# Final RMS norm reworked: gain applied before the root is known, last scaling split between ScalarE and VectorE, one fill matmul count changed

A Trainium2 kernel in raw Bass, reviewed for correctness before it was run.

## The reference

~~~python
import math
import jax, jax.numpy as jnp
from jax import lax
import numpy as np
D_MODEL = 1024
BATCH = 1
SEQ = 256
DEPTH = 2
CHUNK = 64
N_MIXERS = 2
N_POOL_LAYERS = (DEPTH + 1) // 2
N_ATTN_LAYERS = DEPTH // 2
RMS_EPS = 1e-6
POOL_WINDOWS = (2, 4, 8, 16)
POOL_GROUPS = len(POOL_WINDOWS)
POOL_GW = D_MODEL // POOL_GROUPS
N_HEADS = 8
HEAD_DIM = 64
D_ATTN = N_HEADS * 2 * HEAD_DIM
Q_BLOCK = 128
ATTN_SCALE = HEAD_DIM ** -0.5
SUBLN_EPS = 1e-5
NEG_INF = -1e30
N_GROUPS = 4
EXPERTS_PER_GROUP = 8
N_EXPERTS = N_GROUPS * EXPERTS_PER_GROUP
TOP_K = 2
D_EXPERT = 512
DISPATCH_BLOCK = 256
kernel_name = "hybrid_pool_diffattn_hiermoe"
def rms_norm(x, g, eps=RMS_EPS):
    xf = x.astype(jnp.float32)
    y = xf * lax.rsqrt(jnp.mean(xf * xf, axis=-1, keepdims=True) + eps)
    return (y * g.astype(jnp.float32)).astype(x.dtype)
def alibi_slopes(n_heads):
    return jnp.array([2.0 ** (-8.0 * (h + 1) / n_heads) for h in range(n_heads)], dtype=jnp.float32)
def pool_mixer(h, w, scale):
    B, S, D = h.shape
    hf = h.astype(jnp.float32)
    outs = []
    for gi, win in enumerate(POOL_WINDOWS):
        hg = hf[..., gi * POOL_GW:(gi + 1) * POOL_GW]
        cs = jnp.cumsum(hg, axis=1)
        lagged = jnp.pad(cs[:, :-win], ((0, 0), (win, 0), (0, 0)))
        cnt = jnp.minimum(jnp.arange(S) + 1, win).astype(jnp.float32)
        mix = (cs - lagged) / cnt[None, :, None] - hg
        outs.append(jnp.einsum('bsc,cd->bsd', mix.astype(h.dtype), w[gi]))
    return jnp.concatenate(outs, axis=-1) * scale
def diff_attention(h, wq, wk, wv, wo, lq1, lk1, lq2, lk2, subln_g, layer_idx):
    B, S, _ = h.shape
    nb = S // Q_BLOCK
    q = (h @ wq).reshape(B, S, N_HEADS, 2, HEAD_DIM)
    k = (h @ wk).reshape(B, S, N_HEADS, 2, HEAD_DIM)
    v = (h @ wv).reshape(B, S, N_HEADS, 2 * HEAD_DIM)
    lam_init = 0.8 - 0.6 * math.exp(-0.3 * layer_idx)
    f32 = jnp.float32
    lam = (jnp.exp(jnp.sum(lq1.astype(f32) * lk1.astype(f32)))
           - jnp.exp(jnp.sum(lq2.astype(f32) * lk2.astype(f32))) + lam_init)
    slopes = alibi_slopes(N_HEADS)
    sk = jnp.arange(S)
    k_chunk = sk // CHUNK
    q_blocks = q.reshape(B, nb, Q_BLOCK, N_HEADS, 2, HEAD_DIM).transpose(1, 0, 2, 3, 4, 5)
    def one_block(args):
        qb, bi = args
        tq = bi * Q_BLOCK + jnp.arange(Q_BLOCK)
        s = jnp.einsum('bqhcd,bkhcd->bhcqk', qb, k).astype(f32) * ATTN_SCALE
        dist = jnp.abs(tq[:, None] - sk[None, :]).astype(f32)
        allowed = k_chunk[None, :] <= (tq // CHUNK)[:, None]
        bias = jnp.where(allowed[None], -slopes[:, None, None] * dist[None], NEG_INF)
        p = jax.nn.softmax(s + bias[None, :, None], axis=-1)
        a = (p[:, :, 0] - lam * p[:, :, 1]).astype(v.dtype)
        return jnp.einsum('bhqk,bkhe->bqhe', a, v)
    o = lax.map(one_block, (q_blocks, jnp.arange(nb)))
    o = o.transpose(1, 0, 2, 3, 4).reshape(B, S, N_HEADS, 2 * HEAD_DIM)
    o = rms_norm(o, subln_g, SUBLN_EPS) * (1.0 - lam_init)
    return o.reshape(B, S, D_ATTN) @ wo
def hier_moe(h, wg, bg, we, be, w1, w3, w2):
    B, S, D = h.shape
    N = B * S
    xf = h.reshape(N, D)
    f32 = jnp.float32
    g_prob = jax.nn.softmax((xf @ wg).astype(f32) + bg.astype(f32), axis=-1)
    g_p, g_idx = lax.top_k(g_prob, 1)
    e_logits = ((xf @ we).astype(f32) + be.astype(f32)).reshape(N, N_GROUPS, EXPERTS_PER_GROUP)
    e_in = jnp.take_along_axis(e_logits, g_idx[:, :, None], axis=1)[:, 0]
    top_v, top_i = lax.top_k(e_in, TOP_K)
    gate = g_p * jax.nn.softmax(top_v, axis=-1)
    e_flat = (g_idx * EXPERTS_PER_GROUP + top_i).reshape(-1)
    tok_flat = jnp.repeat(jnp.arange(N), TOP_K)
    w_flat = gate.reshape(-1)
    NK = N * TOP_K
    order = jnp.argsort(e_flat)
    e_sorted = e_flat[order]
    tok_sorted = tok_flat[order]
    w_sorted = w_flat[order]
    counts = jnp.bincount(e_flat, length=N_EXPERTS)
    padded = ((counts + DISPATCH_BLOCK - 1) // DISPATCH_BLOCK) * DISPATCH_BLOCK
    pad_end = jnp.cumsum(padded)
    pad_start = pad_end - padded
    off_start = jnp.cumsum(counts) - counts
    dest = pad_start[e_sorted] + jnp.arange(NK) - off_start[e_sorted]
    n_slots = NK + N_EXPERTS * DISPATCH_BLOCK
    n_blocks = n_slots // DISPATCH_BLOCK
    slot_tok = jnp.zeros((n_slots,), jnp.int32).at[dest].set(tok_sorted)
    slot_w = jnp.zeros((n_slots,), h.dtype).at[dest].set(w_sorted.astype(h.dtype))
    block_expert = jnp.minimum(
        jnp.searchsorted(pad_end, jnp.arange(n_blocks) * DISPATCH_BLOCK, side='right'),
        N_EXPERTS - 1)
    xs = xf[slot_tok].reshape(n_blocks, DISPATCH_BLOCK, D)
    def expert_block(args):
        xb, e = args
        a = jax.nn.silu(xb @ w1[e]) * (xb @ w3[e])
        return a @ w2[e]
    ys = lax.map(expert_block, (xs, block_expert)).reshape(n_slots, D)
    y = jnp.zeros((N, D), h.dtype).at[slot_tok].add(ys * slot_w[:, None])
    return y.reshape(B, S, D)
def setup_inputs(seed: int = 0) -> dict:
    key = jax.random.key(seed)
    ks = jax.random.split(key, 24)
    f32 = jnp.float32
    D = D_MODEL
    def nrm(k, shape, scale):
        return jax.random.normal(k, shape, f32) * scale
    return {
        "x": nrm(ks[0], (BATCH, SEQ, D), 1.0),
        "norm_mix_g": 1.0 + nrm(ks[1], (DEPTH, D), 0.02),
        "norm_ffn_g": 1.0 + nrm(ks[2], (DEPTH, D), 0.02),
        "pool_w": nrm(ks[3], (N_POOL_LAYERS, POOL_GROUPS, POOL_GW, POOL_GW), POOL_GW ** -0.5),
        "pool_scale": 1.0 + nrm(ks[4], (N_POOL_LAYERS, D), 0.02),
        "attn_wq": nrm(ks[5], (N_ATTN_LAYERS, D, D_ATTN), D ** -0.5),
        "attn_wk": nrm(ks[6], (N_ATTN_LAYERS, D, D_ATTN), D ** -0.5),
        "attn_wv": nrm(ks[7], (N_ATTN_LAYERS, D, D_ATTN), D ** -0.5),
        "attn_wo": nrm(ks[8], (N_ATTN_LAYERS, D_ATTN, D), D_ATTN ** -0.5),
        "attn_lq1": nrm(ks[9], (N_ATTN_LAYERS, HEAD_DIM), 0.1),
        "attn_lk1": nrm(ks[10], (N_ATTN_LAYERS, HEAD_DIM), 0.1),
        "attn_lq2": nrm(ks[11], (N_ATTN_LAYERS, HEAD_DIM), 0.1),
        "attn_lk2": nrm(ks[12], (N_ATTN_LAYERS, HEAD_DIM), 0.1),
        "attn_subln_g": 1.0 + nrm(ks[13], (N_ATTN_LAYERS, 2 * HEAD_DIM), 0.02),
        "moe_wg": nrm(ks[14], (DEPTH, D, N_GROUPS), D ** -0.5),
        "moe_bg": nrm(ks[15], (DEPTH, N_GROUPS), 0.01),
        "moe_we": nrm(ks[16], (DEPTH, D, N_EXPERTS), D ** -0.5),
        "moe_be": nrm(ks[17], (DEPTH, N_EXPERTS), 0.01),
        "moe_w1": nrm(ks[18], (DEPTH, N_EXPERTS, D, D_EXPERT), D ** -0.5),
        "moe_w3": nrm(ks[19], (DEPTH, N_EXPERTS, D, D_EXPERT), D ** -0.5),
        "moe_w2": nrm(ks[20], (DEPTH, N_EXPERTS, D_EXPERT, D), D_EXPERT ** -0.5),
        "final_g": 1.0 + nrm(ks[21], (D,), 0.02),
    }
def reference(x, norm_mix_g, norm_ffn_g, pool_w, pool_scale, attn_wq, attn_wk, attn_wv, attn_wo,
              attn_lq1, attn_lk1, attn_lq2, attn_lk2, attn_subln_g, moe_wg, moe_bg, moe_we, moe_be,
              moe_w1, moe_w3, moe_w2, final_g):
    for i in range(DEPTH):
        h = rms_norm(x, norm_mix_g[i])
        j = i // N_MIXERS
        if i % N_MIXERS == 0:
            x = x + pool_mixer(h, pool_w[j], pool_scale[j])
        else:
            x = x + diff_attention(h, attn_wq[j], attn_wk[j], attn_wv[j], attn_wo[j],
                                   attn_lq1[j], attn_lk1[j], attn_lq2[j], attn_lk2[j],
                                   attn_subln_g[j], i)
        h = rms_norm(x, norm_ffn_g[i])
        x = x + hier_moe(h, moe_wg[i], moe_bg[i], moe_we[i], moe_be[i],
                         moe_w1[i], moe_w3[i], moe_w2[i])
    return rms_norm(x, final_g)
_drawn_inputs = setup_inputs
def setup_inputs(seed=0):
    import zlib
    import numpy as np
    out = dict(_drawn_inputs(seed))
    spreads = {}
    factors = {'attn_lq1': 5.111,
     'attn_lk1': 8.0,
     'attn_subln_g': 10.373,
     'moe_bg': 9.282,
     'moe_be': 3.298,
     'final_g': 7.547,
     'attn_lq2': 8.0,
     'attn_lk2': 8.0}
    for name, (base, spread) in spreads.items():
        noise = np.random.default_rng([zlib.crc32(name.encode()), seed]).standard_normal(out[name].shape)
        drawn = base * np.exp(spread * noise) if base else spread * noise
        out[name] = __import__('jax').numpy.asarray(drawn.astype(out[name].dtype))
    for name, factor in factors.items():
        out[name] = (out[name] * factor).astype(out[name].dtype)
    return out
~~~

## The kernel before

This version passed the check below.

Parts that the change does not touch are left out, as marked.

~~~python
import math
from contextlib import ExitStack
import numpy as np
import concourse.bass as bass
from concourse import mybir
F32 = mybir.dt.float32
I32 = mybir.dt.int32
ALU = mybir.AluOpType
ACT = mybir.ActivationFunctionType
AX = mybir.AxisListType.X
P = 128
S, D = 256, 1024
TH = S // P
KT = D // P
NH, HD = 8, 64
NG, EPG = 4, 8
NE = NG * EPG
F = 512
JT = F // P
SB = 32
NB = 2
CAP = SB * NB
PASSES = S // CAP
E4 = P // SB
GPB = 8
BODY = GPB * E4
ITERS = NE // BODY
LONG = (0, 2)
KPR = KT // E4
NGRP = NE // E4
ACC = 4
RING = 8
CH = 4096
CPE = 3
ACH = 8
WINDOWS = (2, 4, 8, 16)
RMS_EPS, SUB_EPS = 1e-6, 1e-5
BIG = 1024.0
PEN = 1e30
LAM_INIT = 0.8 - 0.6 * math.exp(-0.3)
LW = P + S
NR = NG + NE
assert GPB % 2 == 0 and NGRP % 2 == 0
assert (CPE * NE) % RING == 0 and ACH % RING == 0 and (CPE * BODY) % RING == 0
C_ID, C_U, C_ONE, C_DIST = 0, P, 2 * P, 3 * P
C_IOTA = C_DIST + LW
C_PLACE = C_IOTA + CAP
C_GROUP = C_PLACE + NE
C_BAND = C_GROUP + NE
BW = S + P
C_ALL = C_BAND + len(WINDOWS) * BW
FILL_LAST = 1
FILL_NEXT = 3
# ... lines 54 to 73 left out
def build(nc, x, norm_mix_g, norm_ffn_g, pool_w, pool_scale, wq, wk, wv, wo, lq1, lk1, lq2, lk2, subln_g,
          moe_wg, moe_bg, moe_we, moe_be, moe_w1, moe_w3, moe_w2, final_g, consts, out):
    with ExitStack() as ctx:
        def sb(name, shape, dt=F32):
            return ctx.enter_context(nc.sbuf_tensor(name, shape, dt))
        def sem(name):
            return ctx.enter_context(nc.semaphore(name))
# ... lines 81 to 96 left out
        R = sb("R", [P, TH, NE + E4])
        W = sb("W", [P, TH, NE])
        A = sb("A", [P, TH, NE])
# ... lines 100 to 135 left out
        ps = ctx.enter_context(nc.psum_tensor("ps", [P, 8, 512], F32))
# ... lines 137 to 139 left out
        FIRST = (5, 7, 4, 6)
        EARLY = (0, 1, 2, 3)
        LOGITS, RANKS = (5, 7), (6, 5)
# ... lines 143 to 189 left out
        STEPS = ("onehot", "gated", "xg", "xgc", "gu", "exp", "den", "sig", "gh", "act", "actT", "y", "yc_v", "yc_a",
# ... lines 191 to 203 left out
        EARLY_C, ASIDE_C = RING + CPE - 1, CPE - 1
        SPARE_C, FILL_C, LATE_C = 2 * CPE - 1, RING + 2 * CPE - 1, 3 * CPE - 1
        LAST_C = CPE * (NE - 1)
# ... lines 207 to 217 left out
        def _(sp):
# ... lines 219 to 223 left out
            def load_half(layer, c, half, signal):
                cols = slice(2048 * half, 2048 * half + 2048)
                sp.dma_start(ring[:, c % RING, cols], chunk_parts(layer, c // CPE, c % CPE)[:, cols]).then_inc(signal, 16)
            def row(dst, src):
                return sp.dma_start(dst, src.to_broadcast([P] + list(src.shape[1:])))
# ... lines 229 to 245 left out
            for layer in range(2):
                if layer == 1:
                    sp.dma_start(spare[:, :], chunk_parts(1, 1, CPE - 1)).then_inc(s_spare, 16)
                for slot in range(RING):
# ... lines 250 to 254 left out
                    if layer == 1:
                        sp.wait_ge(*attn_used[slot])
                    c = slot + RING if layer == 1 and slot in (ASIDE_C, SPARE_C) else slot
                    load(slot, chunk_parts(layer, c // CPE, c % CPE), loaded[slot])
                if layer == 1:
# ... lines 260 to 266 left out
                for c in range(RING, steady):
                    if layer == 1 and c == LATE_C:
                        sp.wait_ge(s_half, 1)
                        load_half(1, c, 0, loaded[c % RING])
                        load_half(1, c + 1, 0, s_early)
                    elif layer == 1 and c == LATE_C + 1:
                        sp.wait_ge(used[1], NE + 1)
                        load_half(1, c, 1, loaded[c % RING])
                    elif c == LAST_C:
                        sp.wait_ge(used[(c - RING) % CPE], layer * NE + (c - RING) // CPE + 1)
                        load_half(layer, c, 0, s_first)
# ... lines 278 to 282 left out
                        load_half(layer, c + 2, 0, s_fill)
                        load_half(layer, c + 2, 1, loaded[(c + 2) % RING])
                    elif c < LAST_C and (layer == 0 or c not in (EARLY_C, FILL_C)):
                        stream(ITERS - 1, c)
                if layer == 1:
                    row(gain[:, :], final_g.rearrange("(a d) -> a d", a=1)).then_inc(gain_in, 16)
                fb = more[layer]
                sp.wait_ge(s_route, layer + 1)
                most = sp.value_load(cnt[0:1, NE + NGRP:NE + NGRP + 1], min_val=0, max_val=S)
                with sp.If(most > CAP):
                    sp.wait_ge(main["y"], NE * (layer + 1))
                    with sp.Fori(0, PASSES - 1) as m:
                        with sp.If(most > CAP * m + CAP):
                            with sp.Fori(0, NE) as e:
                                n = m * NE + e
                                for j in range(CPE):
                                    load(j, chunk_parts(layer, e, j), fb[f"wl{j}"])
                                sp.wait_ge(fb["y"], n + 1)
                                sp.sem_inc(fb["passed"], 1)
                if layer == 0:
                    for c in range(ACH):
                        e, j = divmod(CPE * NE - RING + c, CPE)
                        sp.wait_ge(used[j], e + 1)
                        load(c, attn_parts(c), loaded[c])
                    for i, w in enumerate((lq1, lk1, lq2, lk2)):
                        row(lam4[:, i, :], w[0:1, :]).then_inc(s_lam, 16)
                    row(subg[:, :], subln_g[0:1, :]).then_inc(s_lam, 16)
            for t in range(TH):
                for i in range(2):
                    sp.wait_ge(s_h, 2 + 2 * t + i + 1)
                    cols = slice(512 * i, 512 * (i + 1))
                    sp.dma_start(out[0, t * P:(t + 1) * P, cols], h_sb[:, t, cols]).then_inc(s_out, 16)
            sp.wait_ge(s_out, 64)
        @block.gpsimd
        def _(pool):
            pool.wait_ge(s_wraw, 32)
            for layer in range(2):
                pool.tensor_copy(wr[:, layer, :, 0:NG], wg_raw[:, layer, :].rearrange("p (k n) -> p k n", k=KT)).then_inc(s_wr, 1)
                pool.tensor_copy(wr[:, layer, :, NG:NR], we_raw[:, layer, :].rearrange("p (k n) -> p k n", k=KT)).then_inc(s_wr, 1)
        @block.tensor
        def _(pe):
            def transposes(number, t):
                pe.wait_ge(s_x2, 2 * number + t + 1)
                if number == 1:
                    pe.wait_ge(s_xa, t + 1)
                for k in range(KT):
                    mm = pe.transpose(ps[:, 2 * t + k // 4, (k % 4) * P:(k % 4 + 1) * P],
                                      x_sb[:, t, :].rearrange("p (q k) -> p k q", k=KT)[:, k, :], ident)
                    if k % 4 == 3:
                        mm.then_inc(s_tr, 1)
            def keep_clock(products, bank):
                for _ in range(products):
                    pe.matmul(ps[:, bank, :], zero, cst[:, 0:512], start=True, stop=True)
            def broadcast(r, bank):
                p = slice(32 * r, 32 * r + 1)
                for i in range(2):
                    mm = pe.matmul(ps[:, bank + i, :], ones_row[p, :], rows[p, 512 * i:512 * (i + 1)], start=True, stop=True)
# ... lines 340 to 354 left out
            def token_counts():
                pe.matmul(ps[:, RANKS[0], 0:NE], ones, A[:, 0, :], start=True, stop=False)
                pe.matmul(ps[:, RANKS[0], 0:NE], ones, A[:, 1, :], start=False, stop=True).then_inc(s_count, 1)
            def gather(signal, u, r, bank=4, cols=slice(0, NB * P)):
                for q in range(KPR):
                    kt = KPR * r + q
                    for t in range(TH):
                        mm = pe.matmul(xg_ps(bank)[:, q, cols], h_sb[:, t, kt * P:(kt + 1) * P],
                                       onehot[:, u, t].rearrange("p b e s -> p (b e s)")[:, cols],
                                       start=(t == 0), stop=(t == TH - 1))
                mm.then_inc(signal, 1)
# ... lines 366 to 369 left out
            def first_blocks(layer, t):
                pe.wait_ge(s_hn, 2 * layer + t + 1)
                if t == 0:
                    pe.wait_ge(s_place0, layer + 1)
# ... lines 374 to 391 left out
            def group(s, g, u, placed, rounds, fullest, tokens, chunk, gates_of, first=False, last=None, short=False):
                def second_block(count, step):
                    if short:
                        return
# ... lines 396 to 400 left out
                def expert(k):
# ... lines 402 to 404 left out
                    if by_halves:
                        pe.wait_ge(s_first, 32 * (last + 1))
                        lo, hi = sorted((LAST_C % RING, (LAST_C + 1) % RING))
                    else:
# ... lines 409 to 436 left out
                    if last is not None:
                        pe.wait_ge(s_g4, last * E4 + k + 1)
                        for b in range(1 if short else NB):
                            for t in range(TH):
                                mm = pe.transpose(gt4_ps[:, b, t * P:(t + 1) * P],
                                                  gated4[:, t, b, :, :].rearrange("p i s -> p (i s)"), ident)
                        mm.then_inc(s_gt4, 1)
                    elif k == E4 - 1:
                        keep_clock(FILL_LAST, 7)
                    if k == 1 and last is None:
                        pe.wait_ge(s["gated"], gates_of)
                        pe.wait_ge(s["xgc"], rounds + k + 1)
                        for b in range(1 if short else NB):
                            for t in range(TH):
                                mm = pe.transpose(gt_ps[:, b, t * P:(t + 1) * P],
# ... lines 452 to 465 left out
                    def outputs(w):
# ... lines 467 to 469 left out
                        down(w, 0, range(2, 3))
                        second_block(count, lambda: down(w, 1, range(0, 4)))
                        down(w, 0, range(3, 4)).then_inc(s["y"], 1)
                    def from_ring():
                        if by_halves:
                            pe.wait_ge(s_fill, 16 * (last + 1))
                            slot = (LAST_C + 2) % RING
                        else:
                            slot = chunk(k, 2)
                        outputs((ring[:, slot, 0:2048], ring[:, slot, 2048:4096]))
                    if first and k == 0:
                        pe.wait_ge(s_aside, 32)
                        outputs(aside)
                    elif first and k == 1:
                        pe.wait_ge(s_spare, 16)
                        outputs((spare[:, 0:2048], spare[:, 2048:4096]))
                    elif first and k == 2:
                        pe.wait_ge(s_late, 16)
                        outputs((ring[:, chunk(k, 2), 0:2048], late))
                    else:
                        from_ring()
                    if last is not None:
                        scatter_one(k, n1, count)
                        if k < TH:
                            for i in range(2):
                                pe.matmul(acc[:, k, i, :], ident, x_sb[:, k, 512 * i:512 * (i + 1)], start=False, stop=False,
                                          skip_group_check=True)
                    if k == E4 - 2:
                        keep_clock(FILL_NEXT, 7)
                    if k == E4 - 1 and last is None:
                        keep_clock(FILL_LAST, 7)
                def wave(b, swap):
                    for i in range(4):
                        r, t = slice(SB * i, SB * (i + 1)), (i + swap) % 2
                        mm = pe.matmul(acc[:, t, i // 2, 256 * (i % 2):256 * (i % 2 + 1)], gateT[r, b, t * P:(t + 1) * P],
                                       y4[r, b, :], start=False, stop=False, skip_group_check=True)
                    return mm
                def scatter_one(k, n1, count):
                    pe.wait_ge(s_gtc4, last * E4 + k + 1)
                    pe.wait_ge(s["yc_v"], n1)
                    if short:
                        pe.sem_inc(s_wave1, 2)
                    else:
                        with pe.If(count > SB):
                            pe.wait_ge(s["yc_a"], n1)
                            for swap in range(2):
                                wave(1, swap).then_inc(s_wave1, 1)
                                pe.wait_ge(s_wave1, 2 * (last * E4 + k) + swap + 1)
                        with pe.Else():
                            pe.sem_inc(s_wave1, 2)
                    for swap in range(2):
                        mm = wave(0, swap).then_inc(s_wave, 1)
                        if swap == 0 or k < E4 - 1:
                            pe.wait_ge(s_wave, 2 * (last * E4 + k) + swap + 1)
                def scatter(blocks):
                    for t in range(TH):
                        for i in range(2):
                            for b in range(blocks):
                                mm = pe.matmul(acc[:, t, i, :], gateT[:, b, t * P:(t + 1) * P],
                                               y[:, b, 512 * i:512 * (i + 1)], start=False, stop=False,
                                               skip_group_check=True)
                            mm.then_inc(s["sc"], 1)
                for k in range(E4):
                    expert(k)
                if last is not None:
                    return
                most = None if short else fullest()
                for half in ("yc_v", "yc_a"):
                    pe.wait_ge(s[half], g * E4 + E4)
                if short:
                    scatter(1)
                elif most is None:
                    scatter(NB)
                else:
                    with pe.If(most > SB):
                        scatter(NB)
                    with pe.Else():
                        scatter(1)
            def experts(layer, rest):
                u0 = use_before(layer)
                def one_group(gg, short):
                    g = layer * NGRP + gg
                    def fullest():
                        return pe.value_load(cnt[0:1, NE + gg:NE + gg + 1], min_val=0, max_val=S)
                    def tokens(k):
                        e = gg * E4 + k
                        return pe.value_load(cnt[0:1, e:e + 1], min_val=0, max_val=S)
# ... lines 557 to 598 left out
            broadcast(1, 6)
            pe.wait_ge(s_h, 2)
            pe.wait_ge(s_band, 16)
            for m in range(KT):
# ... lines 603 to 631 left out
            def second_layer():
# ... lines 633 to 738 left out
                project(1, range(NH - 1, NH))
                transposes(2, 1)
                keep_clock(1, 4)
                logits_of(1, 2, 1)
                first_blocks(1, 0)
                keep_clock(1, 4)
                ranks(1, 1)
                token_counts()
                first_blocks(1, 1)
                experts(1, lambda fuller: more_passes(1))
            def more_passes(layer):
                most = pe.value_load(cnt[0:1, NE + NGRP:NE + NGRP + 1], min_val=0, max_val=S)
                with pe.If(most > CAP):
                    passes(layer, most)
            def after_first(fuller):
                if fuller:
                    more_passes(0)
                second_layer()
            experts(0, after_first)
        @block.scalar
        def _(act_e):
            chain = [0]
            def norm(count, t, squares=None):
                squares = h_sb[:, t, :] if squares is None else squares
                tokens = x_sb[:, t, :]
                if count == 0:
                    act_e.wait_ge(s_x[t], 16)
                elif count == 4:
                    act_e.wait_ge(s_go, 2)
                    tokens = acc[:, t, :, :].rearrange("p i n -> p (i n)")
                else:
                    act_e.wait_ge(s_x2, 2 * (count - 1) + t + 1)
                one = slice(t, t + 1)
                act_e.activation(squares, tokens, ACT.Square, accum_out=ssq[:, one]).then_inc(s_ssq, 1)
                act_e.wait_ge(s_ssq, 2 * count + t + 1)
                chain[0] += 1
                act_e.activation(root_x[:, one], ssq[:, one], ACT.Ln, scale=1.0 / D, bias=eps_x).then_inc(s_a, 1)
                act_e.wait_ge(s_a, chain[0])
                act_e.activation(root_x[:, one], root_x[:, one], ACT.Exp, scale=-0.5).then_inc(s_root, 1)
            def copy_hT(number, t):
                act_e.wait_ge(s_tr, 4 * number + 2 * t + 1)
                for k in range(4):
                    ins = act_e.mul(hT[:, k, t * P:(t + 1) * P], ps[:, 2 * t, k * P:(k + 1) * P], hT_gain(number)[:, k:k + 1])
                ins.then_inc(s_hT[1], 1)
            def with_gain(layer, u, r, bank, cols):
                for q in range(KPR):
                    kt = KPR * r + q
                    ins = act_e.mul(xg[:, u, kt].rearrange("p b e s -> p (b e s)")[:, cols], xg_ps(bank)[:, q, cols],
                                    gcol[:, 1 + layer, kt:kt + 1])
                return ins
            def gathered(s, layer, u, r, number, bank=4):
                act_e.wait_ge(s["xg"], number)
                with_gain(layer, u, r, bank, slice(0, NB * P)).then_inc(s["xgc"], 1)
            def first_gathered(s, layer, rounds):
                for r in range(E4):
                    gathered(s, layer, 0, r, rounds + r + 1, FIRST[r])
            def first_blocks_gathered(layer):
                for r in range(E4):
                    act_e.wait_ge(main["xg"], layer * (NGRP + 1) * E4 + r + 1)
                    with_gain(layer, 0, r, EARLY[r], slice(0, P)).then_inc(main["xgc"], 1)
                act_e.wait_ge(s_route, layer + 1)
                most = act_e.value_load(cnt[0:1, NE:NE + 1], min_val=0, max_val=S)
                with act_e.If(most > SB):
                    for r in range(E4):
                        act_e.wait_ge(s_xg1[layer], r + 1)
                        with_gain(layer, 0, r, FIRST[r], slice(P, 2 * P)).then_inc(s_xg1c[layer], 1)
            def group(s, layer, g, u, rounds, gates, gates_of, last=False):
                for k in range(E4):
                    n1 = g * E4 + (k + 1)
                    act_e.wait_ge(s["gu"], n1)
                    act_e.activation(sg[:, 0, :, :], gu_ps[:, :, gates(k), :], ACT.Exp, scale=-1.0).then_inc(s["exp"], 1)
                    gathered(s, layer, 1 - u, k, rounds + k + 1)
                    if last:
                        act_e.wait_ge(s_gt4, layer * E4 + k + 1)
                        act_e.copy(gateT[:, :, :], gt4_ps).then_inc(s_gtc4, 1)
# ... lines 814 to 838 left out
            def route(layer):
                act_e.wait_ge(s_dg, 2 * layer + 1)
                act_e.activation(small[:, 400:408], small[:, 408:416], ACT.Exp).then_inc(s_eg, 1)
                act_e.wait_ge(s_dg, 2 * layer + 2)
                act_e.activation(small[:, 416:418], small[:, 418:420], ACT.Exp).then_inc(s_eg, 1)
            act_e.preload_act_table_set("natural_log_exp_and_others")
            act_e.wait_ge(s_z, 1)
# ... lines 846 to 855 left out
            def normalise_tokens(layer, t):
                act_e.wait_ge(s_r, 4 * layer + t + 1)
                act_e.mul(h_sb[:, t, :].rearrange("p (k q) -> p k q", k=KT),
                          x_sb[:, t, :].rearrange("p (q k) -> p k q", k=KT), root_x[:, t:t + 1]).then_inc(s_hn, 1)
            act_e.wait_ge(gcol_in, 48)
            norm(1, 0, work[:, 0:D])
# ... lines 862 to 867 left out
            experts(0)
            act_e.wait_ge(s_go, 1)
            for t in range(TH):
                act_e.copy(x_sb[:, t, 512:1024], acc[:, t, 1, :]).then_inc(s_xa, 1)
            for t in range(TH):
                copy_hT(1, t)
                act_e.wait_ge(s_xa, t + 1)
                norm(2, t)
            for t in range(TH):
                act_e.wait_ge(s_vp, t + 1)
                act_e.wait_ge(s_r, 2 + t + 1)
                act_e.mul(v_sb[:, t, 0:512], ps[:, 2 * t, :], root_x[:, t:t + 1]).then_inc(s_vs[1], 1)
            act_e.wait_ge(s_ls, 1)
            act_e.activation(small[:, 434:436], small[:, 432:434], ACT.Exp).then_inc(s_le, 1)
            def copy_weights(h):
                act_e.wait_ge(s_aT, h + 1)
                act_e.copy(aT[:, h % 2, :], ps[:, 4 + 3 * (h % 2), 0:LW]).then_inc(s_aTc, 1)
            def output_root(h):
# ... lines 886 to 888 left out
                for t in range(TH):
                    chain[0] += 1
                    act_e.activation(junk_o[:, t, :], ps[:, 5 + h % 2, t * P:(t + 1) * P], ACT.Square,
                                     accum_out=small[:, 460 + t:461 + t]).then_inc(s_a, 1)
                act_e.wait_ge(s_a, chain[0])
                act_e.activation(small[:, 462:464], small[:, 460:462], ACT.Ln, scale=1.0 / (2 * HD), bias=eps_o)\
                     .then_inc(s_osq, 1)
                act_e.wait_ge(s_osq, h + 1)
                act_e.activation(small[:, 464:466], small[:, 462:464], ACT.Exp, scale=-0.5).then_inc(s_oroot, 1)
            def exponentials(h):
                act_e.wait_ge(s_m, 4 * (h + 1))
                for c in range(2):
                    for t, cols in ((0, slice(0, P)), (1, slice(P, LW))):
                        at = 440 + 8 * (h % 2) + 2 * c + t
                        act_e.activation(prob[:, h % 2, c, cols], prob[:, h % 2, c, cols], ACT.Exp,
                                         bias=small[:, at:at + 1], accum_out=small[:, at + 4:at + 5]).then_inc(s_ex, 1)
            def copy_output(h):
                act_e.wait_ge(s_oT, h + 1)
                act_e.copy(qT[:, h, :], ps[:, 5 + h % 2, S:2 * S]).then_inc(s_oTc, 1)
            for h in range(NH + 4):
                if 2 <= h <= NH + 1:
                    copy_weights(h - 2)
                if 3 <= h <= NH + 2:
                    output_root(h - 3)
                if 1 <= h <= NH:
                    exponentials(h - 1)
                if 4 <= h:
                    copy_output(h - 4)
            copy_hT(2, 0)
            for t in range(TH):
                norm(3, t, work[:, 4608:4608 + D])
                normalise_tokens(1, t)
            route(1)
            experts(1)
            for t in range(TH):
                norm(4, t)
        @block.vector
        def _(ve):
            chain = [0]
            def then(ins):
                chain[0] += 1
                ins.then_inc(s_v, 1)
                ve.wait_ge(s_v, chain[0])
            def newton(root, mean, factor):
                if root.shape[1] == 1:
                    then(ve.scalar_tensor_tensor(factor, root, mean, root, ALU.mult, ALU.mult))
                else:
                    then(ve.tensor_tensor(factor, root, root, ALU.mult))
                    then(ve.tensor_tensor(factor, factor, mean, ALU.mult))
                then(ve.scalar_tensor_tensor(root, factor, 1.5, root, ALU.add, ALU.mult))
            def root(count, t):
                one = slice(t, t + 1)
                ve.wait_ge(s_ssq, 2 * count + t + 1)
                then(ve.tensor_scalar(mean_x[:, one], ssq[:, one], -0.5 / D, -0.5 * RMS_EPS, ALU.mult, ALU.add))
                ve.wait_ge(s_root, 2 * count + t + 1)
                newton(root_x[:, one], mean_x[:, one], newt_x[:, one])
            def norm(count, t, g):
                root(count, t)
                ve.scalar_tensor_tensor(h_sb[:, t, :], x_sb[:, t, :], root_x[:, t:t + 1], g, ALU.mult, ALU.mult).then_inc(s_h, 1)
            def copy_hT(number, t, first=1):
                ve.wait_ge(s_tr, 4 * number + 2 * t + 2)
                for i in range(first, 2):
                    ins = ve.tensor_tensor(hT[:, 4 * i:4 * i + 4, t * P:(t + 1) * P],
                                           ps[:, 2 * t + i, :].rearrange("p (k s) -> p k s", k=4),
                                           hT_gain(number)[:, 4 * i:4 * i + 4].unsqueeze(2).to_broadcast([P, 4, P]), ALU.mult)
                ins.then_inc(s_hT[0], 1)
            def token_factor(count, t):
                root(count, t)
                ve.sem_inc(s_r, 1)
            def sm(at, *shape):
                n = int(np.prod(shape))
                v = small[:, at:at + n]
                return v if len(shape) == 1 else v.rearrange("p (a b) -> p a b", a=shape[0])
            def wide(v, n):
                return v.unsqueeze(2).to_broadcast([P, v.shape[1], n])
# ... lines 964 to 967 left out
            def choose(layer, t):
                L, hit, M = sm(192, TH, NR)[:, t], sm(264, TH, NE)[:, t], sm(328, TH, NE)[:, t]
                one = slice(t, t + 1)
                gtop, gidx = sm(392, TH)[:, one], sm(394, TH)[:, one]
                dg, d2 = sm(408, TH, NG)[:, t], sm(418, TH)[:, one]
# ... lines 973 to 975 left out
                if layer == 0 and t == 0:
                    ve.wait_ge(s_rb, 64)
                then(ve.scalar_tensor_tensor(L, ps[:, LOGITS[t], 0:NR], root_x[:, one], rb[:, layer, :], ALU.mult, ALU.add))
                first_max(L[:, 0:NG], NG, gtop, hit[:, 0:NG], gidx)
                then(ve.tensor_scalar(M, group_of, gidx, -PEN, ALU.not_equal, ALU.mult))
# ... lines 981 to 987 left out
                first_max(M, NE, v2, hit, idx2)
                ve.scalar_tensor_tensor(A[:, t, :], places, idx2, one1, ALU.is_equal, ALU.add).then_inc(s_A, 1)
                ins = ve.tensor_tensor(d2, v2, v1, ALU.subtract)
                if t == TH - 1:
                    ins.then_inc(s_dg, 1)
                then(ve.tensor_scalar(one2, places, idx2, None, ALU.is_equal))
            def rank(layer, t):
                ve.wait_ge(s_rk, 2 * layer + t + 1)
                then(ve.scalar_tensor_tensor(R[:, t, 0:NE], ps[:, RANKS[t], 0:NE], 1.0, A[:, t, :], ALU.add, ALU.mult))
                place_block(t, 0, 0, 0).then_inc(main["onehot"] if t == TH - 1 else s_place0, 1)
            def count_tokens(layer):
                for t in range(TH):
# ... lines 1000 to 1033 left out
            def gate_rows(s, n1, blocks, m):
                b = slice(0, blocks)
                ve.wait_ge(s["exp"], n1)
                ve.tensor_scalar(sg[:, 1, b, :], sg[:, 0, b, :], 1.0, None, ALU.add).then_inc(s["den"], 1)
                ve.wait_ge(s["den"], n1)
                ve.reciprocal(sg[:, 2, b, :], sg[:, 1, b, :]).then_inc(s["sig"], 1)
# ... lines 1040 to 1047 left out
                ins.then_inc(s["actT"], 1)
            def group(s, g, gl, u, placed, tokens, gates, last=None):
                ve.wait_ge(s["xg"], placed * E4)
                place(s, gl + 1, 1 - u)
# ... lines 1052 to 1084 left out
            def experts(layer):
# ... lines 1086 to 1088 left out
                with ve.Fori(0, ITERS) as it:
                    for gg in range(GPB):
                        def tokens(k, gg=gg):
                            return ve.value_load(cnt[0:1, bass.ds(it * BODY + (gg * E4 + k), 1)], min_val=0, max_val=S)
                        group(main, it * GPB + (layer * NGRP + gg), it * GPB + gg, gg % 2,
# ... lines 1094 to 1098 left out
                with ve.If(most > CAP):
                    with ve.Fori(0, PASSES - 1) as m:
                        with ve.If(most > CAP * m + CAP):
                            ve.tensor_scalar(R[:, :, 0:NE], R[:, :, 0:NE], -float(CAP), None, ALU.add).then_inc(fb["shift"], 1)
                            ve.wait_ge(fb["shift"], m + 1)
                            place(fb, 0, 0)
# ... lines 1105 to 1109 left out
            def sums_done(layer):
                ve.wait_ge(s_wave, TH * E4 * (layer + 1))
                ve.sem_inc(s_go, 1)
            def residual(t, done, before):
                for i in range(2):
                    ve.wait_ge(done, before + 2 * t + i + 1)
                    xs = x_sb[:, t, 512 * i:512 * (i + 1)]
                    ins = ve.tensor_tensor(xs, xs, ps[:, 2 * t + i, :], ALU.add)
# ... lines 1118 to 1132 left out
            for t in range(TH):
                ve.wait_ge(s_po, t + 1)
                then(ve.tensor_tensor(h_sb[:, t, :], gain[:, :], ps[:, 4 + 2 * t:6 + 2 * t, :].rearrange("p a b -> p (a b)"),
                                      ALU.mult))
                ve.tensor_tensor(x_sb[:, t, :], x_sb[:, t, :], h_sb[:, t, :], ALU.add).then_inc(s_x2, 1)
            ve.wait_ge(gcol_in, 48)
            ve.wait_ge(s_c, 16)
# ... lines 1140 to 1150 left out
            for t in range(TH):
                ve.tensor_copy(x_sb[:, t, 0:512], acc[:, t, 0, :]).then_inc(s_x2, 1)
            for t in range(TH):
                copy_hT(1, t)
# ... lines 1155 to 1178 left out
            def logits(h):
                ve.wait_ge(s_S, h + 1)
                for c in range(2):
                    ve.scalar_tensor_tensor(prob[:, h % 2, c, :], dist, -(2.0 ** (-8.0 * (h + 1) / NH)),
                                            ps[:, 2 + c, 0:LW], ALU.mult, ALU.add).then_inc(s_L, 1)
                ve.wait_ge(s_L, 2 * (h + 1))
                for c in range(2):
                    for t, cols in ((0, slice(0, P)), (1, slice(P, LW))):
                        at = 440 + 8 * (h % 2) + 2 * c + t
                        ve.tensor_reduce(small[:, at:at + 1], prob[:, h % 2, c, cols], AX, ALU.max, negate=True)\
                          .then_inc(s_m, 1)
            def weights(h):
# ... lines 1191 to 1194 left out
                then(ve.tensor_scalar(r[:, 2:4], r[:, 2:4], lam, None, ALU.mult))
                for t, cols in ((0, slice(0, P)), (1, slice(P, LW))):
                    ins = ve.tensor_scalar(prob[:, h % 2, 1, cols], prob[:, h % 2, 1, cols], r[:, 2 + t:3 + t], None, ALU.mult)
                then(ins)
                ve.scalar_tensor_tensor(kT[:, h, 0:P], prob[:, h % 2, 0, 0:P], r[:, 0:1], prob[:, h % 2, 1, 0:P],
                                        ALU.mult, ALU.subtract)
                then(ve.scalar_tensor_tensor(qT[:, h, :], prob[:, h % 2, 0, P:LW], r[:, 1:2], prob[:, h % 2, 1, P:LW],
                                             ALU.mult, ALU.subtract))
                ve.sem_inc(s_p, 1)
            def normalise(h):
                ve.wait_ge(s_osq, h + 1)
                then(ve.tensor_scalar(mean_o, small[:, 460:462], -0.5 / (2 * HD), -0.5 * SUB_EPS, ALU.mult, ALU.add))
                ve.wait_ge(s_oroot, h + 1)
                newton(small[:, 464:466], mean_o, newt_o)
                for t in range(TH):
                    ins = ve.scalar_tensor_tensor(h_sb[:, t, h * P:(h + 1) * P], ps[:, 5 + h % 2, t * P:(t + 1) * P],
                                                  small[:, 464 + t:465 + t], subg[:, :], ALU.mult, ALU.mult)
                ins.then_inc(s_os, 1)
            for h in range(NH + 3):
                if h < NH:
                    copy_queries_keys(h)
                if 1 <= h <= NH:
                    logits(h - 1)
                if 3 <= h:
                    normalise(h - 3)
                if 1 <= h <= NH:
                    weights(h - 1)
            for t in range(TH):
                residual(t, s_wo, 0)
                copy_hT(2, t, 1 - t)
                token_factor(3, t)
                choose(1, t)
                rank(1, t)
            count_tokens(1)
            experts(1)
            ve.wait_ge(gain_in, 16)
            sums_done(1)
            for t in range(TH):
                root(4, t)
                for i in range(2):
                    cols = slice(512 * i, 512 * (i + 1))
                    ve.scalar_tensor_tensor(h_sb[:, t, cols], acc[:, t, i, :], root_x[:, t:t + 1], gain[:, cols],
                                            ALU.mult, ALU.mult).then_inc(s_h, 1)
_INS = ["x", "norm_mix_g", "norm_ffn_g", "pool_w", "pool_scale", "attn_wq", "attn_wk", "attn_wv", "attn_wo",
        "attn_lq1", "attn_lk1", "attn_lq2", "attn_lk2", "attn_subln_g", "moe_wg", "moe_bg", "moe_we", "moe_be",
        "moe_w1", "moe_w3", "moe_w2", "final_g"]
def kernel(**inputs):
    import concourse.bacc as bacc
    from concourse.bass_utils import run_bass_kernel_spmd
    nc = bacc.Bacc("TRN2", target_bir_lowering=False, num_devices=1, dynamic_dma_scratch_size=1024)
    arrays, args = {}, []
    for name in _INS + ["consts"]:
        a = shape_constants() if name == "consts" else np.ascontiguousarray(inputs[name])
        arrays[f"in_{name}"] = a
        args.append(nc.dram_tensor(f"in_{name}", a.shape, mybir.dt.from_np(a.dtype), kind="ExternalInput").ap())
    args.append(nc.dram_tensor("out_x", (1, S, D), F32, kind="ExternalOutput").ap())
    build(nc, *args)
    r = run_bass_kernel_spmd(nc, [arrays], core_ids=[0])
    return r.results[0]["out_x"]
~~~

## The change

The tail after the last expert group is shortened. VectorE multiplies the accumulated tokens by the final gain while ScalarE computes the sums of squares. Both token halves then share one Ln, one Exp and one Newton step. The remaining scaling by the root is split, with VectorE taking half 0 and ScalarE half 1, and SP stores each 512-column piece as it becomes ready. The last group also issues fewer clock-keeping matmuls.

~~~diff
--- before.py
+++ after.py
@@ -306,11 +306,11 @@
                         load(c, attn_parts(c), loaded[c])
                     for i, w in enumerate((lq1, lk1, lq2, lk2)):
                         row(lam4[:, i, :], w[0:1, :]).then_inc(s_lam, 16)
                     row(subg[:, :], subln_g[0:1, :]).then_inc(s_lam, 16)
-            for t in range(TH):
-                for i in range(2):
-                    sp.wait_ge(s_h, 2 + 2 * t + i + 1)
+            for i in range(2):
+                for t, scaled, before in ((0, s_h, 2), (1, s_hn, 4)):
+                    sp.wait_ge(scaled, before + i + 1)
                     cols = slice(512 * i, 512 * (i + 1))
                     sp.dma_start(out[0, t * P:(t + 1) * P, cols], h_sb[:, t, cols]).then_inc(s_out, 16)
             sp.wait_ge(s_out, 64)
         @block.gpsimd
@@ -494,9 +494,9 @@
                             for i in range(2):
                                 pe.matmul(acc[:, k, i, :], ident, x_sb[:, k, 512 * i:512 * (i + 1)], start=False, stop=False,
                                           skip_group_check=True)
                     if k == E4 - 2:
-                        keep_clock(FILL_NEXT, 7)
+                        keep_clock(FILL_NEXT if last is None else FILL_LAST, 7)
                     if k == E4 - 1 and last is None:
                         keep_clock(FILL_LAST, 7)
                 def wave(b, swap):
                     for i in range(4):
@@ -762,11 +762,8 @@
                 squares = h_sb[:, t, :] if squares is None else squares
                 tokens = x_sb[:, t, :]
                 if count == 0:
                     act_e.wait_ge(s_x[t], 16)
-                elif count == 4:
-                    act_e.wait_ge(s_go, 2)
-                    tokens = acc[:, t, :, :].rearrange("p i n -> p (i n)")
                 else:
                     act_e.wait_ge(s_x2, 2 * (count - 1) + t + 1)
                 one = slice(t, t + 1)
                 act_e.activation(squares, tokens, ACT.Square, accum_out=ssq[:, one]).then_inc(s_ssq, 1)
@@ -919,10 +916,20 @@
                 norm(3, t, work[:, 4608:4608 + D])
                 normalise_tokens(1, t)
             route(1)
             experts(1)
-            for t in range(TH):
-                norm(4, t)
+            act_e.wait_ge(s_go, 2)
+            for t in range(TH):
+                act_e.activation(work[:, D * t:D * (t + 1)], acc[:, t, :, :].rearrange("p i n -> p (i n)"), ACT.Square,
+                                 accum_out=ssq[:, t:t + 1]).then_inc(s_ssq, 1)
+            act_e.wait_ge(s_ssq, 10)
+            act_e.activation(root_x, ssq, ACT.Ln, scale=1.0 / D, bias=eps_x).then_inc(s_a, 1)
+            act_e.wait_ge(s_a, chain[0] + 1)
+            act_e.activation(root_x, root_x, ACT.Exp, scale=-0.5).then_inc(s_root, 2)
+            act_e.wait_ge(s_r, 7)
+            for i in range(2):
+                cols = slice(512 * i, 512 * (i + 1))
+                act_e.mul(h_sb[:, 1, cols], h_sb[:, 1, cols], root_x[:, 1:2]).then_inc(s_hn, 1)
         @block.vector
         def _(ve):
             chain = [0]
             def then(ins):
@@ -1228,14 +1235,21 @@
             count_tokens(1)
             experts(1)
             ve.wait_ge(gain_in, 16)
             sums_done(1)
-            for t in range(TH):
-                root(4, t)
+            for t in (1, 0):
                 for i in range(2):
                     cols = slice(512 * i, 512 * (i + 1))
-                    ve.scalar_tensor_tensor(h_sb[:, t, cols], acc[:, t, i, :], root_x[:, t:t + 1], gain[:, cols],
-                                            ALU.mult, ALU.mult).then_inc(s_h, 1)
+                    ins = ve.tensor_tensor(h_sb[:, t, cols], acc[:, t, i, :], gain[:, cols], ALU.mult)
+            then(ins)
+            ve.wait_ge(s_ssq, 10)
+            then(ve.tensor_scalar(mean_x, ssq, -0.5 / D, -0.5 * RMS_EPS, ALU.mult, ALU.add))
+            ve.wait_ge(s_root, 10)
+            newton(root_x, mean_x, newt_x)
+            ve.sem_inc(s_r, 1)
+            for i in range(2):
+                cols = slice(512 * i, 512 * (i + 1))
+                ve.tensor_scalar(h_sb[:, 0, cols], h_sb[:, 0, cols], root_x[:, 0:1], None, ALU.mult).then_inc(s_h, 1)
 _INS = ["x", "norm_mix_g", "norm_ffn_g", "pool_w", "pool_scale", "attn_wq", "attn_wk", "attn_wv", "attn_wo",
         "attn_lq1", "attn_lk1", "attn_lq2", "attn_lk2", "attn_subln_g", "moe_wg", "moe_bg", "moe_we", "moe_be",
         "moe_w1", "moe_w3", "moe_w2", "final_g"]
 def kernel(**inputs):
~~~

## The check

The check is the build for the chip, then a run in the instruction-level simulator with its race detector on. The run must end, and the outputs must be finite and agree with the reference within bounds. The ways it can end:

A. it passes
B. a data race: two accesses to the same memory (SBUF, PSUM or DRAM) that nothing orders, a PSUM bank conflict among them
C. a semaphore race: a wait that different increments can meet, or an increment or clear that is not ordered with a wait and can change what the wait sees
D. deadlock or hang: instructions wait on each other for ever, whether the build finds the cycle, the simulator stops, or the run times out
E. NaN or inf turns up in an output or on the way
F. wrong values: finite, but they differ from the reference by more than the check allows
G. a read of memory that was never written or still holds another tile's data, or an access out of bounds
H. the build refuses the kernel: no space, an operand or instruction that the hardware rules do not allow, or a check of the builder such as low-precision accumulation
I. the chip stops the program with an error

## The review, before the run

**PSUM banks 0–3 (`acc`), the least trusted place.**
- PE writes them. Both readers start only after all waves: VectorE through `ve.wait_ge(s_wave, TH * E4 * (layer + 1))`, which is 16, and ScalarE through `act_e.wait_ge(s_go, 2)`. No write races a read.
- The two readers are not ordered against each other. ScalarE squares `acc[:, 0]` (banks 0–1), then `acc[:, 1]` (banks 2–3). VectorE runs `for t in (1, 0)`, so it takes banks 2, 3, 0, 1.
- The old code had VectorE wait on `s_ssq` for each half, so the two engines never shared a bank.
- Estimated times, using the Trainium skill's "VectorE: DVE Perf Modes" cycle table: a 512-column PSUM read on VectorE takes about (120+512)/0.96 = 658 ns, so banks 2 and 3 are finished near 1.3 µs. A 1024-column Square takes about 1.0 µs, so the second Square starts at about 1.0–1.15 µs.
- The instructions can therefore overlap on bank 3. ScalarE's stream reaches bank 3 only about 0.43 µs into that Square, after VectorE has left. VectorE reaches bank 0 after ScalarE has finished there.
- The skill's "PSUM — Partial Sum Buffer" says read against read on one bank and quadrant also collides. Only timing separates these two. A checker that demands an order between reads, or compares whole instruction spans, would report it. One that looks for conflicts involving a write would not.

**Semaphore counts.**
- `s_ssq`: four earlier norms of two give 8; the two new Squares make 10. Both waits ask for 10.
- `s_root`: 8, then `then_inc(s_root, 2)` gives 10; VectorE waits for 10. A compute instruction adding 2 is new in the visible code, and a builder rule against it would be a surprise.
- `s_a`: ScalarE waits for `chain[0] + 1`. Each earlier visible `s_a` increment advances `chain`, so the Ln is the next count.
- `s_r`: earlier waits go 1–2, 3–4, 5–6; the new `sem_inc` makes 7.
- `s_h`: 2 from the first norm; SP waits for 3 and 4, and VectorE adds two.
- `s_hn`: 4 from `normalise_tokens`; SP waits for 5 and 6, and ScalarE adds two.
- `s_out`: four stores of 16 give 64.
- The wait chain `s_go` → `s_ssq` → `s_root` → `s_r` → `s_hn` has no cycle.

**`h_sb`.**
- VectorE now writes it right after `s_wave`. PE's last gathers read it earlier: ScalarE's `gathered` waits on them before the `gateT` copy, and PE waits on that copy through `s_gtc4` before each scatter.
- The four products run in order and `then(ins)` waits on the last. ScalarE reads half 1 only after `s_r` reaches 7, which follows that wait.
- The halves are then scaled in place by different engines, and each store waits for the right semaphore.

**`work[:, 0:2048]`.**
- This is the new scratch for the squares, disjoint per half. Its aliases are in omitted lines.
- Expert reads and copies are ordered before the last wave, and so before `s_go`. If it aliases `xg`, the last `gathered` precedes the `gateT` copy that PE waits on.
- `gain` cannot lie in the first 1024 columns, because `norm(1, 0, work[:, 0:D])` already overwrites them while VectorE may still read `gain`.

**`ssq`, `root_x`, `mean_x`.**
- Ln waits for both accumulator outputs and Exp waits for Ln. VectorE's Newton step waits for Exp.
- The names are now passed without a slice. If they are plain tensor handles rather than views, the build might object; `mean_o` and `newt_o` are already passed bare.

**Numerics.** `newton` with two columns takes the general branch, giving (1.5 − 0.5·mean·r²)·r. The output is (acc·gain)·root, which differs from before only in rounding. `gain_in` is still awaited before `gain` is read.

**Fill matmuls.** `keep_clock` writes bank 7 with no semaphore. In the last group it now issues one product instead of three, a subset of what ran before.

Everything closes except the unordered reads of banks 0–3. The code places them apart in time, no write is involved, and a conventional race check accepts two reads.

Chances: A 58%, B 28%, C 2%, D 2%, E 1%, F 3%, G 2%, H 3%, I 1%.

Forecast: A

## The result

The version failed with a data race.

~~~text
PsumBankConflict: PSUM bank conflict (core 0): DVE READ(ps) and the earlier Activation READ(ps) both use PSUM bank 2, partitions 0-31, and nothing orders them: the earlier instruction is Activation instruction #484 and engine DVE is only synchronized with Activation instructions through #482. Two engines may not access one 2048-byte PSUM bank within the same 32-partition quadrant at the same time, reads included and whether or not their bytes overlap (here partitions 0-127 on Activation and 0-127 on DVE): the bank is one single-ported RAM per partition and the hardware does not arbitrate. On trn2 the NEFF runs to completion and NRT reports TRAINIUM_NC_ERROR_TYPE_PSUM_COLLISION (NRT_EXEC_COMPLETED_WITH_ERR, code 1004), a colliding read can return corrupted data and a colliding Activation or DVE write is mostly dropped; measured for every pairing of a PE write, an Activation read or write and a DVE read or write in one block, clean across quadrants and across banks. Order the two with a semaphore wait, or put them on different banks. (neuron-cc's scheduler fences such pairs, in a pass concourse does not run; Tile serializes the accesses to each PSUM bank.)
Prior Instruction I-27054 : ACT Activation out=[dt.float32@work_set+1024:[[6144, 128], [1, 1024]], dt.float32@small_set+1:[[1088, 128], [1, 1]]] in=[dt.float32@ps_set+1024:[[4096, 128], [1, 1024]], 0, 1, 0] func=ActivationFunctionType.Square  update:S[s_ssq]++1
Current Instruction I-30731 : DVE TensorTensor out=[dt.float32@h_sb_set+1024:[[2048, 128], [1, 512]]] in=[dt.float32@ps_set+1024:[[4096, 128], [1, 512]], dt.float32@late_set:[[2048, 128], [1, 512]]] op=AluOpType.mult 
  Fi
~~~

## The repair

A later version passed the same check. Against the failing version:

~~~diff
--- before.py
+++ after.py
@@ -302,19 +302,19 @@
                 if layer == 0:
                     for c in range(ACH):
                         e, j = divmod(CPE * NE - RING + c, CPE)
                         sp.wait_ge(used[j], e + 1)
                         load(c, attn_parts(c), loaded[c])
                     for i, w in enumerate((lq1, lk1, lq2, lk2)):
                         row(lam4[:, i, :], w[0:1, :]).then_inc(s_lam, 16)
                     row(subg[:, :], subln_g[0:1, :]).then_inc(s_lam, 16)
             for i in range(2):
-                for t, scaled, before in ((0, s_h, 2), (1, s_hn, 4)):
+                for t, scaled, before in ((0, s_hn, 4), (1, s_h, 2)):
                     sp.wait_ge(scaled, before + i + 1)
                     cols = slice(512 * i, 512 * (i + 1))
                     sp.dma_start(out[0, t * P:(t + 1) * P, cols], h_sb[:, t, cols]).then_inc(s_out, 16)
             sp.wait_ge(s_out, 64)
         @block.gpsimd
         def _(pool):
             pool.wait_ge(s_wraw, 32)
             for layer in range(2):
                 pool.tensor_copy(wr[:, layer, :, 0:NG], wg_raw[:, layer, :].rearrange("p (k n) -> p k n", k=KT)).then_inc(s_wr, 1)
@@ -911,30 +911,30 @@
                     exponentials(h - 1)
                 if 4 <= h:
                     copy_output(h - 4)
             copy_hT(2, 0)
             for t in range(TH):
                 norm(3, t, work[:, 4608:4608 + D])
                 normalise_tokens(1, t)
             route(1)
             experts(1)
-            act_e.wait_ge(s_go, 2)
-            for t in range(TH):
+            for t in range(TH):
+                act_e.wait_ge(s_go, 2 + t)
                 act_e.activation(work[:, D * t:D * (t + 1)], acc[:, t, :, :].rearrange("p i n -> p (i n)"), ACT.Square,
                                  accum_out=ssq[:, t:t + 1]).then_inc(s_ssq, 1)
             act_e.wait_ge(s_ssq, 10)
             act_e.activation(root_x, ssq, ACT.Ln, scale=1.0 / D, bias=eps_x).then_inc(s_a, 1)
             act_e.wait_ge(s_a, chain[0] + 1)
             act_e.activation(root_x, root_x, ACT.Exp, scale=-0.5).then_inc(s_root, 2)
             act_e.wait_ge(s_r, 7)
             for i in range(2):
                 cols = slice(512 * i, 512 * (i + 1))
-                act_e.mul(h_sb[:, 1, cols], h_sb[:, 1, cols], root_x[:, 1:2]).then_inc(s_hn, 1)
+                act_e.mul(h_sb[:, 0, cols], h_sb[:, 0, cols], root_x[:, 0:1]).then_inc(s_hn, 1)
         @block.vector
         def _(ve):
             chain = [0]
             def then(ins):
                 chain[0] += 1
                 ins.then_inc(s_v, 1)
                 ve.wait_ge(s_v, chain[0])
             def newton(root, mean, factor):
                 if root.shape[1] == 1:
@@ -1230,31 +1230,33 @@
                 residual(t, s_wo, 0)
                 copy_hT(2, t, 1 - t)
                 token_factor(3, t)
                 choose(1, t)
                 rank(1, t)
             count_tokens(1)
             experts(1)
             ve.wait_ge(gain_in, 16)
             sums_done(1)
-            for t in (1, 0):
-                for i in range(2):
-                    cols = slice(512 * i, 512 * (i + 1))
-                    ins = ve.tensor_tensor(h_sb[:, t, cols], acc[:, t, i, :], gain[:, cols], ALU.mult)
-            then(ins)
+            def with_final_gain(t, i):
+                cols = slice(512 * i, 512 * (i + 1))
+                return ve.tensor_tensor(h_sb[:, t, cols], acc[:, t, i, :], gain[:, cols], ALU.mult)
+            with_final_gain(1, 1).then_inc(s_go, 1)
+            ve.wait_ge(s_ssq, 9)
+            with_final_gain(0, 0)
+            then(with_final_gain(0, 1))
             ve.wait_ge(s_ssq, 10)
             then(ve.tensor_scalar(mean_x, ssq, -0.5 / D, -0.5 * RMS_EPS, ALU.mult, ALU.add))
             ve.wait_ge(s_root, 10)
             newton(root_x, mean_x, newt_x)
             ve.sem_inc(s_r, 1)
-            for i in range(2):
-                cols = slice(512 * i, 512 * (i + 1))
-                ve.tensor_scalar(h_sb[:, 0, cols], h_sb[:, 0, cols], root_x[:, 0:1], None, ALU.mult).then_inc(s_h, 1)
+            ve.scalar_tensor_tensor(h_sb[:, 1, 0:512], acc[:, 1, 0, :], root_x[:, 1:2], gain[:, 0:512],
+                                    ALU.mult, ALU.mult).then_inc(s_h, 1)
+            ve.tensor_scalar(h_sb[:, 1, 512:1024], h_sb[:, 1, 512:1024], root_x[:, 1:2], None, ALU.mult).then_inc(s_h, 1)
 _INS = ["x", "norm_mix_g", "norm_ffn_g", "pool_w", "pool_scale", "attn_wq", "attn_wk", "attn_wv", "attn_wo",
         "attn_lq1", "attn_lk1", "attn_lq2", "attn_lk2", "attn_subln_g", "moe_wg", "moe_bg", "moe_we", "moe_be",
         "moe_w1", "moe_w3", "moe_w2", "final_g"]
 def kernel(**inputs):
     import concourse.bacc as bacc
     from concourse.bass_utils import run_bass_kernel_spmd
     nc = bacc.Bacc("TRN2", target_bir_lowering=False, num_devices=1, dynamic_dma_scratch_size=1024)
     arrays, args = {}, []
     for name in _INS + ["consts"]:
~~~

## Which parts matter

Each of these was run through the same check:

- the repair without its part at lines 311 to 311 (from `for t, scaled, before in ((0, s_h, 2), (1, s_hn, 4)):`) of the failing version: failed with a data race ("RaceCondition: Single-core race (core 0) / READ(h_sb) without proper synchronization with prior op WRITE(h_sb) which is Activation instruction #487, but this READ is only synchronized with Activation instructions through #486. The current op is SDMA packets on HWDGE queue of SP (qSPDynamicHW) engines 0,1,2,3,4,5,6,7,8,9,10,11,12,13,14,15 (#231 on engine 0). / Prior Instruction I-27061 : ACT Activation wait:S[s_r]>=7 out=[dt.float32@h_sb_set:[[2048, 128], [1, 512]]] in=[dt.float32@h_sb_set:[[2048, 128], [1, 512]], 0, dt.float32@small_set+4:[[1088, 128], [")
- the repair without its part at lines 931 to 931 (from `act_e.mul(h_sb[:, 1, cols], h_sb[:, 1, cols], root_x[:, 1:2]).then_inc`) of the failing version: failed with a data race ("RaceCondition: Single-core race (core 0) / WRITE(h_sb) without proper synchronization with prior op WRITE(h_sb) which is Activation instruction #487, but this WRITE is only synchronized with Activation instructions through #486. / Prior Instruction I-27061 : ACT Activation wait:S[s_r]>=7 out=[dt.float32@h_sb_set+1024:[[2048, 128], [1, 512]]] in=[dt.float32@h_sb_set+1024:[[2048, 128], [1, 512]], 0, dt.float32@small_set+5:[[1088, 128], [1, 1]], 0] func=ActivationFunctionType.Identity  update:S[s_hn]++1")
- the repair without its part at lines 1249 to 1251 (from `for i in range(2):`) of the failing version: failed with a data race ("RaceCondition: Single-core race (core 0) / READ(h_sb) without proper synchronization with prior op WRITE(h_sb) which is Activation instruction #487, but this READ is only synchronized with Activation instructions through #486. / Prior Instruction I-27061 : ACT Activation wait:S[s_r]>=7 out=[dt.float32@h_sb_set:[[2048, 128], [1, 512]]] in=[dt.float32@h_sb_set:[[2048, 128], [1, 512]], 0, dt.float32@small_set+4:[[1088, 128], [1, 1]], 0] func=ActivationFunctionType.Identity  update:S[s_hn]++1")
- only the part of the repair at lines 311 to 311 (from `for t, scaled, before in ((0, s_h, 2), (1, s_hn, 4)):`) of the failing version: failed with a data race, as before
- only the part of the repair at lines 920 to 922 (from `act_e.wait_ge(s_go, 2)`) of the failing version: failed with a data race, as before
- only the part of the repair at lines 931 to 931 (from `act_e.mul(h_sb[:, 1, cols], h_sb[:, 1, cols], root_x[:, 1:2]).then_inc`) of the failing version: failed with a data race, as before

## Why

**The fault.** After the last wave, two engines read the same `acc` banks and nothing orders them.

- VectorE calls `sums_done(1)`, which brings `s_go` to 2. It then goes straight into `for t in (1, 0)`, so its first product reads `acc[:, 1, 0, :]`, bank 2.
- ScalarE passes `act_e.wait_ge(s_go, 2)` and issues both Squares with no further wait on VectorE. Square `t=0` reads banks 0–1 and Square `t=1` reads banks 2–3.
- VectorE's next wait on ScalarE is `ve.wait_ge(s_ssq, 10)`, which comes after all four products.

The operands in the message identify the pair. The DVE input `ps_set+1024` with output `h_sb_set+1024` is the product for `t=1, i=0`. Activation #484 reads 1024 columns from `ps_set+1024` and accumulates into `small_set+1`, so it is Square `t=1`. The part runs name the first final `mul` as #487. Counting back through Exp, Ln and the two Squares makes Square `t=0` #483. DVE is synchronized only through #482, so it is ordered against neither Square.

The earlier version was ordered. `root(4, t)` waits for `s_ssq` at 9, then 10, before VectorE reads that half.

**What the repair does.** It orders every bank:

- Bank 3: `with_final_gain(1, 1).then_inc(s_go, 1)` brings `s_go` to 3, and Square `t=1` now waits for `2 + t` = 3.
- Banks 0 and 1: VectorE reads them after `ve.wait_ge(s_ssq, 9)`, that is after Square `t=0`. Square `t=1` may run meanwhile, but on other banks.
- Bank 2: VectorE's one read of it in the tail is now the fused `scalar_tensor_tensor`, after `ve.wait_ge(s_ssq, 10)` and so after Square `t=1`.

This is a cure by semaphores. It does not merely silence the check.

**The supporting lines.** The fused operation makes VectorE the last writer of half 1, so ScalarE takes half 0 and SP swaps its waits. Leaving out any one of the three parts gave a race on `h_sb`:

- Without line 311, the store of half 0 waits on `s_h` while Activation #487 writes that half.
- Without line 931, both engines write half 1.
- Without lines 1249–1251, VectorE still scales half 0, which ScalarE now writes.

These parts make the exchange of halves consistent. Lines 311 and 931 do not order the banks; lines 1249–1251 also hold the late read of bank 2. Line 311 alone and line 931 alone failed as before.

Lines 920–922 alone also failed with a data race. By the visible lines `s_go` would then stop at 2, so Square `t=1` could not start. That points to the `t=0` pair, but the message of that run is not printed.

**A smaller cure, not run.** Keep the failing version's roles. Read half 0 first after `ve.wait_ge(s_ssq, 9)`, then half 1 after `ve.wait_ge(s_ssq, 10)`.

**Unrelated.** The fill-matmul change, `then_inc(s_root, 2)` and the shared Newton step remain in the version that passed.

**Not settled.** No run isolates the new product order at the top of the tail. The message gives no times, so the actual overlap is unknown.

## On a chip

It can do harm: the Trainium skill's "PSUM — Partial Sum Buffer" reports that overlapping ScalarE and VectorE reads of one bank and quadrant raised the collision error on every execute measured, with status 1004 and mostly wrong data for the readers. Whether these two reads would overlap on a given chip run depends on timing that nothing shown measures.

## The review in hindsight

The review found the cause and chose another letter. It named the two unordered readers of `acc`, noted that the old wait on `s_ssq` was gone, and cited the rule that read against read collides. It gave B 28%.

The wrong step was to follow "Only timing separates these two", which was right, with "a conventional race check accepts two reads". The first sentence already describes a race. The second assumed a milder checker than the cited rule calls for, since that rule counts reads against reads.

The timing estimate did not help either. It had VectorE leave bank 2 at about 658 ns, before the second Square begins. The tool lists that Square as the prior instruction and the VectorE read as the current one, and it objects to the missing order.

The code showed this before any run. Between `sums_done(1)` and `then(ins)` there is no wait on ScalarE, and between the two Squares there is no wait on VectorE. Bank 2 therefore has two readers and no semaphore path between them.

No printed message shows a fault in the review's counts or in the failing version's own `h_sb` ordering. The version that passed keeps the `s_root`, `s_r` and `s_a` arrangement.

## What to carry to other kernels

When work is moved ahead of a wait, list what else that wait ordered. Here the wait on `s_ssq` also kept two readers of the same PSUM banks in order.
For each PSUM bank and quadrant, find a semaphore path between every two accesses to it by different engines, reads against reads included. Do not accept estimated times in place of that path.
When a repair exchanges which engine finishes a buffer, change the writer and the store's wait together; each part left out here gave a new race.
